# A change to a kernel

A Trainium2 kernel in Tile. Each change is traced through the code before it is run; then its result is given, and at the end why.

## The inputs

From the reference program:

~~~python
D_MODEL = 2048
BATCH = 1
SEQ = 512
DEPTH = 1
N_HEADS = 8
N_KV_HEADS = 2
HEAD_DIM = 128
ATTN_WIDTH = N_HEADS * HEAD_DIM
KV_WIDTH = N_KV_HEADS * HEAD_DIM
Q_BLOCK = 128
ROPE_THETA = 10000.0
ROPE_PAIRS = HEAD_DIM // 4
GRID_W = 64
LRU_WIDTH = D_MODEL // 2
LRU_BLOCKS = 8
LRU_BW = LRU_WIDTH // LRU_BLOCKS
LRU_C = 8.0
CONV_W = 4
CONV_PAD = (2, 1)
MIX_WIDTH = ATTN_WIDTH + LRU_WIDTH
IN_WIDTH = ATTN_WIDTH + 2 * KV_WIDTH + ATTN_WIDTH + 2 * LRU_WIDTH
SPLITS = (ATTN_WIDTH,
          ATTN_WIDTH + KV_WIDTH,
          ATTN_WIDTH + 2 * KV_WIDTH,
          2 * ATTN_WIDTH + 2 * KV_WIDTH,
          2 * ATTN_WIDTH + 2 * KV_WIDTH + LRU_WIDTH)
EPS = 1e-6
kernel_name = "hymba_griffin_axialrope_hybrid_block"
_drawn_inputs = setup_inputs
def setup_inputs(seed: int = 0) -> dict:
    key = jax.random.key(seed)
    ks = jax.random.split(key, 16)
    f32 = jnp.float32
    x = jax.random.normal(ks[0], (BATCH, SEQ, D_MODEL), f32)
    norm_w = 1.0 + 0.02 * jax.random.normal(ks[1], (D_MODEL,), f32)
    w_in = jax.random.normal(ks[2], (D_MODEL, IN_WIDTH), f32) * D_MODEL ** -0.5
    q_norm_w = 1.0 + 0.02 * jax.random.normal(ks[3], (HEAD_DIM,), f32)
    k_norm_w = 1.0 + 0.02 * jax.random.normal(ks[4], (HEAD_DIM,), f32)
    conv_w = jax.random.normal(ks[5], (CONV_W, 1, LRU_WIDTH), f32) * CONV_W ** -0.5
    conv_b = 0.01 * jax.random.normal(ks[6], (LRU_WIDTH,), f32)
    lru_wa = jax.random.normal(ks[7], (2, LRU_BLOCKS, LRU_BW, LRU_BW), f32) * LRU_BW ** -0.5
    lru_ba = 0.01 * jax.random.normal(ks[8], (2, LRU_WIDTH), f32)
    lru_wx = jax.random.normal(ks[9], (2, LRU_BLOCKS, LRU_BW, LRU_BW), f32) * LRU_BW ** -0.5
    lru_bx = 0.01 * jax.random.normal(ks[10], (2, LRU_WIDTH), f32)
    u = jax.random.uniform(ks[11], (2, LRU_WIDTH), f32, minval=0.9, maxval=0.999)
    a0 = u ** (1.0 / LRU_C)
    lru_lambda = jnp.log(a0) - jnp.log1p(-a0)
    attn_norm_w = 1.0 + 0.02 * jax.random.normal(ks[12], (ATTN_WIDTH,), f32)
    lru_norm_w = 1.0 + 0.02 * jax.random.normal(ks[13], (LRU_WIDTH,), f32)
    w_out = jax.random.normal(ks[14], (MIX_WIDTH, D_MODEL), f32) * MIX_WIDTH ** -0.5
    return {"x": x, "norm_w": norm_w, "w_in": w_in, "q_norm_w": q_norm_w, "k_norm_w": k_norm_w,
            "conv_w": conv_w, "conv_b": conv_b, "lru_wa": lru_wa, "lru_ba": lru_ba,
            "lru_wx": lru_wx, "lru_bx": lru_bx, "lru_lambda": lru_lambda,
            "attn_norm_w": attn_norm_w, "lru_norm_w": lru_norm_w, "w_out": w_out}
def setup_inputs(seed=0):
    import zlib
    import numpy as np
    out = dict(_drawn_inputs(seed))
    spreads = {}
    factors = {'norm_w': 3.044,
     'q_norm_w': 7.885,
     'k_norm_w': 7.817,
     'lru_ba': 54.462,
     'lru_bx': 42.226,
     'attn_norm_w': 31.492,
     'lru_norm_w': 29.702,
     'conv_b': 3.218}
    for name, (base, spread) in spreads.items():
        noise = np.random.default_rng([zlib.crc32(name.encode()), seed]).standard_normal(out[name].shape)
        drawn = base * np.exp(spread * noise) if base else spread * noise
        out[name] = __import__('jax').numpy.asarray(drawn.astype(out[name].dtype))
    for name, factor in factors.items():
        out[name] = (out[name] * factor).astype(out[name].dtype)
    return out
~~~

## The kernel

This version passes the check below. Parts that the changes do not touch are left out, as marked.

~~~python
from contextlib import ExitStack
import numpy as np
import concourse.bass as bass
import concourse.tile as tile
from concourse import mybir
from concourse._compat import with_exitstack
from concourse.masks import make_identity
F32 = mybir.dt.float32
F32R = mybir.dt.float32r
AF = mybir.ActivationFunctionType
ALU = mybir.AluOpType
AX = mybir.AxisListType
P = 128
SEQ = 512
DM = 2048
KT = DM // P
NT = SEQ // P
HD = 128
NH = 8
NKV = 2
G = NH // NKV
NB = 8
EPS = 1e-6
GRID_W = 64
ROPE_PAIRS = HD // 4
ROPE_THETA = 10000.0
LRU_K2, LRU_B4 = 12, 9
ATT_K2, ATT_B4 = 9, 9
AHEAD = 600
WARM, WARM2 = 13, 6
STEPS = 2
H = 256
C_Q, C_K, C_GA, C_XR, C_GL = 0, 1024, 1536, 2560, 3584
R_CW, R_CB, R_BA, R_BX, R_LAM, R_AN, R_LN, R_END = 0, 32, 40, 56, 72, 88, 96, 104
@with_exitstack
def hybrid_kernel(
    ctx: ExitStack,
    tc: tile.TileContext,
    x: bass.AP,
    norm_w: bass.AP,
    w_in: bass.AP,
    q_norm_w: bass.AP,
    k_norm_w: bass.AP,
    conv_w: bass.AP,
    conv_b: bass.AP,
    lru_wa: bass.AP,
    lru_ba: bass.AP,
    lru_wx: bass.AP,
    lru_bx: bass.AP,
    lru_lambda: bass.AP,
    attn_norm_w: bass.AP,
    lru_norm_w: bass.AP,
    w_out: bass.AP,
    rope: bass.AP,
    out: bass.AP,
):
    nc = tc.nc
    xf = x.rearrange("b s d -> (b s) d")
    of = out.rearrange("b s d -> (b s) d")
    pools, order = {}, {"left": [], "right": []}
    def opened(name, side):
        pools[name] = tc.alloc_tile_pool(name=name, bufs=1, side=side, reuse_waits="tile")
        order[side].append(name)
        return pools[name]
    def closed(*names):
        for name in names:
            for side in order.values():
                if side and side[-1] == name:
                    side.pop()
                    pools.pop(name).release()
    cp = opened("cp", "left")
    opened("wr", "left")
    opened("xw", "left")
    hring = opened("hq", "right").ring(8 * 2048, name="hring")
    aring = pools["hq"].ring(8 * 2048, name="aring")
    opened("lru", "right")
    ps = ctx.enter_context(tc.tile_pool(name="ps", bufs=4, space=bass.MemoryType.PSUM))
    cnt = [0]
    def nm(s):
        cnt[0] += 1
        return f"{s}_{cnt[0]}"
    def x2():
        return pools["xw"].tile([P, SEQ], F32R, tag="x2", bufs=32, name=nm("x2"))
    def work():
        return ("lru", LRU_K2, LRU_B4) if "lru" in pools else ("att", ATT_K2, ATT_B4)
    def k2(dt=F32, shape=(P, SEQ)):
        pool, n, _ = work()
        return pools[pool].tile(list(shape), dt, tag="k2", bufs=n, name=nm("k2"))
    def b4(dt=F32, shape=(P, 2, SEQ)):
        pool, _, n = work()
        return pools[pool].tile(list(shape), dt, tag="b4", bufs=n, name=nm("b4"))
    def ev():
        for pool, n in (("lru", 4), ("qkv", 8), ("fin", 4)):
            if pool in pools:
                return pools[pool].tile([P, SEQ], F32, tag="ev", bufs=n, name=nm("ev"))
    def pj():
        return ps.tile([P, SEQ], F32, tag="pj", name=nm("pj"))
    def mm():
        return ps.tile([P, SEQ], F32, tag="mm", name=nm("mm"))
    def const(shape, name, dt=F32):
        return cp.tile(list(shape), dt, tag=name, name=name)
    def f(ap):
        return ap.bitcast(F32)
    def mm3(acc, lh, ll, rh, rl, start, stop):
        nc.tensor.matmul(acc, lh, rh, start=start, stop=False)
        nc.tensor.matmul(acc, lh, rl, start=False, stop=False)
        nc.tensor.matmul(acc, ll, rh, start=False, stop=stop)
    ident = const([P, P], "ident")
    make_identity(nc, ident)
    ones = const([P, P], "ones")
    nc.gpsimd.memset(ones, 1.0)
    nhalf = const([P, 48], "nhalf")
    nc.gpsimd.memset(nhalf, -0.5)
    nw_st = const([KT, P], "nw_st")
    vec_st = const([R_END, P], "vec_st")
    def vec_load():
        for lo, src in (
            (R_CW, conv_w.rearrange("t o (n p) -> (t o n) p", p=P)),
            (R_CB, conv_b.rearrange("(n p) -> n p", p=P)),
# ... lines 120 to 124 left out
        ):
            nc.sync.dma_start(vec_st[lo : lo + src.shape[0], :], src)
    nw = const([P, KT], "nw")
    vec = const([P, R_END], "vec")
    def columns(dst, src):
        n = src.shape[0]
        pt = mm()
        nc.tensor.transpose(pt[:, :n], src, ident[:n, :n])
        with tc.high_priority():
            nc.vector.tensor_copy(dst, pt[:, :n])
    def v1(r):
        return vec[:, r : r + 1]
    def wraw(w, r0, c0, nk=1, queue=nc.sync):
        raw = pools["wr"].tile([P, 2, SEQ], F32, tag="wr", bufs=3, name=nm("wr"))
        src = w[r0 : r0 + 2 * P, c0 : c0 + SEQ].rearrange("(k p) e -> p k e", p=P)
        for k in range(nk):
            ks = slice(k * 2 // nk, (k + 1) * 2 // nk)
            queue.dma_start(raw[:, ks, :], src[:, ks, :])
            yield raw
    turn_of = [0]
    def wsplit(raw, k):
        turn_of[0] += k
        pool = pools["wx" if "wx" in pools and turn_of[0] % 2 else "xw"]
        hi = pool.tile([P, SEQ], F32R, tag="wh", bufs=4, name=nm("wh"))
        lo = pool.tile([P, SEQ], F32R, tag="wl", bufs=4, name=nm("wl"))
        nc.scalar.copy(hi, raw[:, k, :])
        nc.vector.tensor_sub(lo, raw[:, k, :], f(hi))
        return hi, lo
    def wload(w, r0, c0):
        with tc.high_priority(AHEAD):
            (raw,) = wraw(w, r0, c0)
            return [wsplit(raw, k) for k in range(2)]
    xh, xl = [None] * KT, [None] * KT
    ssq = const([P, NT, KT // 2], "ssq")
    def xload(c, nk=1):
        xc = b4(shape=(P, NT, 2 * P))
        for k in range(nk):
            ks = slice(k * 2 * P // nk, (k + 1) * 2 * P // nk)
            cs = slice(c * 2 * P + ks.start, c * 2 * P + ks.stop)
            nc.sync.dma_start(xc[:, :, ks], xf[:, cs].rearrange("(t p) d -> p t d", p=P))
            yield xc
    def xturn(xc, kk):
        pt = mm()
        for t in range(NT):
            ks = slice(kk % 2 * P, (kk % 2 + 1) * P)
            nc.tensor.transpose(pt[:, t * P : (t + 1) * P], xc[:, t, ks], ident)
        xh[kk], xl[kk] = x2(), x2()
        nc.scalar.activation(xh[kk], pt, AF.Identity, scale=nw[:, kk : kk + 1])
        nc.vector.scalar_tensor_tensor(
            xl[kk], pt, nw[:, kk : kk + 1], f(xh[kk]), op0=ALU.mult, op1=ALU.subtract
        )
    def xsquare(xc, c):
        for t in range(NT):
            nc.vector.scalar_tensor_tensor(
                xc[:, t, :], xc[:, t, :], 1.0, xc[:, t, :], op0=ALU.mult, op1=ALU.mult,
                accum_out=ssq[:, t, c : c + 1],
            )
    def xchunk(c):
        with tc.high_priority(AHEAD):
            (xc,) = xload(c)
        yield
        with tc.high_priority(AHEAD):
            for k in range(2):
                xturn(xc, 2 * c + k)
        xsquare(xc, c)
        yield
    def rsqrt_mean(dst, src, n, width):
        nc.gpsimd.tensor_scalar(dst, src, 1.0 / n, EPS, op0=ALU.mult, op1=ALU.add)
        nc.gpsimd.tensor_tensor(dst, dst, nhalf[:, :width], op=ALU.pow)
    rstd = const([P, NT], "rstd")
    rbc = const([P, SEQ], "rbc")
    def rows(dst, col, dg):
        for t in range(NT):
            nc.vector.tensor_scalar(dg[:, t, :], ident, col[:, t : t + 1], None, op0=ALU.mult)
        pb = mm()
        nc.tensor.matmul(pb, ones, dg.rearrange("p t q -> p (t q)"), start=True, stop=True)
        nc.vector.tensor_copy(dst, pb)
    def xstats():
        s = const([P, NT], "xsum")
        nc.vector.reduce_sum(s, ssq, axis=AX.X)
        rsqrt_mean(rstd, s, DM, NT)
        rows(rbc, rstd, k2(shape=(P, NT, P)))
    def proj_feat(c0, acc, first=None, given={}):
        acc += [pj() for _ in range(4)]
        for c in range(KT // 2):
            if c == 0 and first:
                for k, (wh, wl) in enumerate(first):
                    for j, (w, x_) in enumerate(((wh, xh), (wl, xh), (wh, xl))):
                        for e in range(4):
                            nc.tensor.matmul(
                                acc[e], w[:, e * P : (e + 1) * P], x_[k],
                                start=k == 0 and j == 0, stop=False,
                            )
                            if (j, e) in ((1, 1), (2, 3)):
                                yield c, 2 * k + j - 1
                        if (k, j) == (0, 0):
                            yield None
                continue
            ws = given[c] if c in given else wload(w_in, c * 2 * P, c0)
            for e in range(4):
                es = slice(e * P, (e + 1) * P)
                for k, (wh, wl) in enumerate(ws):
                    kk = 2 * c + k
                    mm3(acc[e], wh[:, es], wl[:, es], xh[kk], xl[kk], kk == 0, kk == KT - 1)
                yield c, e
    def tok_block(acc, w, r0, c0, lh, ll, nk):
        acc += [pj() for _ in range(NT)]
        for c in range(nk // 2):
            ws = wload(w, r0 + c * 2 * P, c0)
            for t in range(NT):
# ... lines 235 to 238 left out
                yield c, t
    def proj_tok(c0, acc):
        yield from tok_block(acc, w_in, 0, c0, xh, xl, KT)
    def weave(fill, chain):
        for n in chain:
            for _ in range(n):
                next(fill, None)
    def drain(fill):
        for _ in fill:
            pass
    c1 = const([P, 2 * NB], "c1")
    c2 = const([P, 2 * NB], "c2")
    def lru_consts():
        lam = vec[:, R_LAM : R_LAM + 2 * NB]
        w = 2 * NB
        a, y, s, s2, acc = (const([P, w], f"lc{j}") for j in range(5))
        nc.vector.tensor_scalar(a, lam, -1.0, None, op0=ALU.mult)
        nc.vector.tensor_tensor(a, a, lam, op=ALU.max)
        nc.scalar.activation(y, a, AF.Exp, scale=-1.0)
        nc.vector.tensor_scalar(s, y, 2.0, None, op0=ALU.add)
        nc.vector.reciprocal(s, s)
        nc.vector.tensor_mul(s, s, y)
        nc.vector.tensor_mul(s2, s, s)
        nc.vector.tensor_scalar(acc, s2, 1.0 / 17, 1.0 / 15, op0=ALU.mult, op1=ALU.add)
        for j in (13, 11, 9, 7, 5, 3, 1):
            nc.vector.tensor_mul(acc, acc, s2)
            nc.vector.tensor_scalar(acc, acc, 1.0 / j, None, op0=ALU.add)
        nc.vector.tensor_mul(acc, acc, s)
        nc.vector.tensor_scalar(a, lam, -1.0, 0.0, op0=ALU.mult, op1=ALU.max)
        nc.vector.scalar_tensor_tensor(a, acc, 2.0, a, op0=ALU.mult, op1=ALU.add)
        nc.vector.tensor_scalar(c1, a, -8.0, None, op0=ALU.mult)
        nc.vector.tensor_scalar(c2, a, -4.0, None, op0=ALU.mult)
    hp, ap_ = [None] * (NB // 2), [None] * (NH // 2)
    sums = {}
    def evac_bc(acc):
        res = []
        with tc.high_priority():
            for a in acc:
                e = ev()
                nc.vector.tensor_mul(e, a, rbc)
                res.append(e)
        return res
    def lru_half(half, acc):
        grs = []
        for n in range(4 * half, 4 * half + 4):
            gr = k2(shape=(P, 4, P))
            with tc.high_priority(AHEAD):
                nc.sync.dma_start(gr[:, 0:2, :], lru_wa[:, n].rearrange("d c e -> c d e"))
                nc.sync.dma_start(gr[:, 2:4, :], lru_wx[:, n].rearrange("d c e -> c d e"))
            grs.append(gr)
        xrs = evac_bc(acc)
        for b in range(0, 4, 2):
            bs = slice(b, b + 2)
            steps = ((6, 4, 8, 4), (10, 5, 8, 5))[half][bs]
            yield from lru_pair(4 * half + b, xrs[bs], grs[bs], steps, 99 if half and b else 0)
    def lru_pair(n0, xrs, grs, steps, rest):
        xcs, cs, rs, is_, ths = [], [], [], [], []
# ... lines 296 to 344 left out
        for b, n in enumerate((n0, n0 + 1)):
# ... lines 346 to 353 left out
            if b == 0:
                hp[n // 2] = hring.tile([P, 2, SEQ], F32, name=nm("hs"))
            nc.vector.tensor_add(hp[n // 2][:, b, :], i[:, 0, :], i[:, 1, :])
    def lru_squares():
        hsum = pools["rot"].tile([P, 2, SEQ], F32, tag="hsum", name="hsum")
        nc.scalar.activation(hsum, hp[0], AF.Square)
        for pair in hp[1:]:
            yield 2
            sq = pools["rot"].tile([P, 2, SEQ], F32, tag="hsq", bufs=1, name=nm("hsq"))
            nc.scalar.activation(sq, pair, AF.Square)
            nc.vector.tensor_add(hsum, hsum, sq)
        sums["l"] = [hsum[:, k, :] for k in range(2)]
    def rope_consts():
        rq, rk = (pools["rope"].tile([P, NT, 2, HD], F32, name=n, tag=n) for n in ("rq", "rk"))
        for dst, src, sc in ((rk, k_norm_w, 1.0), (rq, q_norm_w, HD**-0.5)):
            nc.sync.dma_start(dst, rope.rearrange("(t p) c d -> p t c d", p=P))
            wb = k2(shape=(P, 2, HD))
            nc.sync.dma_start(wb[:, 0, :], src[None, :].broadcast_to([P, HD]))
            if sc != 1.0:
                nc.vector.tensor_scalar(wb[:, 0, :], wb[:, 0, :], sc, None, op0=ALU.mult)
            nc.vector.tensor_copy(
                wb[:, 1, :].rearrange("p (a s d) -> p a s d", s=2, d=32),
                wb[:, 0, :].rearrange("p (a s d) -> p a s d", s=2, d=32)[:, :, ::-1, :],
            )
            for t in range(NT):
                nc.vector.tensor_mul(dst[:, t], dst[:, t], wb)
        return rq, rk
    def evac_tok(acc, tile_of):
        res = []
        with tc.high_priority():
            for t in range(NT):
                e = tile_of()
                nc.scalar.activation(e, acc[t], AF.Identity, scale=rstd[:, t : t + 1])
                res.append(e)
        return res
    def norm_rope(es, nh, tab):
        es = [e[:, : nh * HD].rearrange("p (h d) -> p h d", d=HD) for e in es]
        rs = []
        for e in es:
            r = pools["rot"].tile([P, nh], F32, tag=f"rr{nh}", bufs=NT, name=nm("rr"))
            for h in range(nh):
                sq = pools["rot"].tile([P, HD], F32, tag="sh", bufs=1, name=nm("sh"))
                nc.scalar.activation(sq, e[:, h, :], AF.Square, accum_out=r[:, h : h + 1])
            rsqrt_mean(r, r, HD, nh)
            rs.append(r)
        for t, (e, r) in enumerate(zip(es, rs)):
            sq = pools["rot"].tile([P, nh, HD], F32, tag="sq", bufs=2, name=nm("sq"))
            nc.vector.tensor_mul(e, e, r[:, :, None].broadcast_to([P, nh, HD]))
            for s in range(2):
                nc.vector.tensor_mul(
                    sq.rearrange("p h (a s d) -> p h a s d", s=2, d=32)[:, :, :, s, :],
                    e.rearrange("p h (a s d) -> p h a s d", s=2, d=32)[:, :, :, 1 - s, :],
                    tab[:, t, 1, :].rearrange("p (a s d) -> p a s d", s=2, d=32)[:, None, :, s, :]
                    .broadcast_to([P, nh, 2, 32]),
                )
            nc.vector.tensor_mul(e, e, tab[:, t, 0, :][:, None, :].broadcast_to([P, nh, HD]))
            nc.vector.tensor_add(e, e, sq)
        return es
# ... lines 412 to 414 left out
    def turn(rot, h):
        pt = mm()
        for t in range(NT):
            nc.tensor.transpose(pt[:, t * P : (t + 1) * P], rot[t][:, h, :], ident)
        return pt
    def split_ps(pt, hi, lo):
        nc.scalar.copy(hi, pt)
        nc.vector.tensor_sub(lo, pt, f(hi))
    def kv(es):
# ... lines 424 to 426 left out
        for t in range(NT):
            vv = es[t][:, NKV * HD :]
            vt = pools["qkv"].tile([P, 2, NKV * HD], F32R, tag="v", bufs=NT, name=nm("v"))
# ... lines 430 to 433 left out
        for h in range(NKV):
            yield (16, 4)[h]
            kt = pools["qkv"].tile([P, 2, SEQ], F32R, tag="kt", bufs=NKV, name=nm("kt"))
# ... lines 437 to 440 left out
        rows(gbc, r, pools["rope"].tile([P, NT, P], F32, tag="kv", bufs=NT, name=nm("kv")))
    def turned(rot, h):
        q = b4(F32R)
        split_ps(turn(rot, h), q[:, 0, :], q[:, 1, :])
        return q[:, 0, :], q[:, 1, :]
    def weights(q, g, t):
# ... lines 447 to 450 left out
        mx = pools["att"].tile([P, 1], F32, tag="mx", bufs=6, name=nm("mx"))
        nc.vector.tensor_reduce(mx, sc, axis=AX.X, op=ALU.max, negate=True)
        p = k2()
        sm = pools["att"].tile([P, 1], F32, tag="sm", bufs=6, name=nm("sm"))
# ... lines 455 to 458 left out
    def turn_weights(p, t, pth, ptl):
        tt = slice(t % 2 * P, (t % 2 + 1) * P)
        pt = mm()
        for s in range(NT):
            nc.tensor.transpose(pt[:, s * P : (s + 1) * P], p[:, s * P : (s + 1) * P], ident)
        p3 = pt.rearrange("p (s q) -> p s q", q=P)
        nc.scalar.copy(pth[:, :, tt], p3)
        nc.vector.tensor_sub(ptl[:, :, tt], p3, f(pth[:, :, tt]))
    def values(h, half, pth, ptl):
# ... lines 468 to 471 left out
        if half == 0 and h % 2 == 0:
            ap_[h // 2] = aring.tile([P, 2, SEQ], F32, name=nm("av"))
        av, asum = ap_[h // 2][:, h % 2, :], sums["a"]
        to = slice(half * 2 * P, (half + 1) * 2 * P)
        nc.vector.tensor_copy(av[:, to], o)
        if half == 1:
            if h == 0:
                nc.scalar.activation(asum, av, AF.Square)
            else:
                sq = k2()
                nc.scalar.activation(sq, av, AF.Square)
                nc.gpsimd.tensor_add(asum, asum, sq)
    def attention(rots):
        qs, ps_, pts = {h: turned(rots[0], h) for h in range(2)}, {}, {}
        yield 13
        last = NH * NT
        for i in range(last + 3):
            h, t = divmod(i, NT)
            if i < last:
                ps_[i] = weights(qs[h], h // G, t)
                if t == 0 and h + 2 < NH:
                    qs[h + 2] = turned(rots[(h + 2) // G], (h + 2) % G)
            j = i - 2
            if 0 <= j < last:
                h, t = divmod(j, NT)
                if t % 2 == 0:
                    pts[j // 2] = b4(F32R, (P, NT, 2 * P)), b4(F32R, (P, NT, 2 * P))
                turn_weights(ps_.pop(j), t, *pts[j // 2])
            j = i - 3
            if j >= 0 and j % 2 == 1:
                values(j // NT, j // 2 % 2, *pts.pop(j // 2))
            yield STEPS
    def gate(gs, pairs, row, sig):
        for e, g in enumerate(gs):
            if e == 0 or sig is not k2:
                ss = [sig() for _ in gs] if sig is k2 else [sig()]
                for s, src in zip(ss, gs if sig is k2 else [g]):
                    nc.scalar.activation(s, src, AF.Sigmoid)
            s = ss[e] if sig is k2 else ss[0]
            yield 4
            dst = pairs[e // 2][:, e % 2, :]
            nc.vector.scalar_tensor_tensor(g, g, v1(row + e), s, op0=ALU.mult, op1=ALU.mult)
            nc.vector.tensor_mul(dst, dst, g)
    def fin_s(shape=(P, SEQ)):
        return pools["fin"].tile(list(shape), F32, tag="s", bufs=2, name=nm("s"))
    def group_rstd(src, name, n):
        pr = mm()
        for t in range(NT):
            for k, part in enumerate(src):
                nc.tensor.matmul(
                    pr[:, t : t + 1], part[:, t * P : (t + 1) * P], ones[:, 0:1],
                    start=k == 0, stop=k == len(src) - 1,
                )
        r = const([P, NT], name)
        nc.vector.tensor_copy(r, pr[:, :NT])
        rsqrt_mean(r, r, n, NT)
        return r
    gbc = const([P, SEQ], "gbc")
    def normed(pair):
        nc.vector.tensor_mul(pair, pair, gbc[:, None, :].broadcast_to([P, 2, SEQ]))
    P1, Q6, Q5, Q7, P2, Q3, Q4 = (0, 0), (5, 5), (4, 3), (3, 4), (2, 2), (6, 1), (1, 6)
    def halves(t):
        return t.rearrange("p k (j e) -> p (k j) e", e=H)
    def combine(src, op):
        res = pools["fin"].tile([P, 4, H], F32, tag="t4", bufs=2, name=nm("t4"))
        a = nc.vector.tensor_tensor
        if op == ALU.add:
            a(res[:, 0:2], src[:, 1:3], src[:, 0:1].broadcast_to([P, 2, H]), op=op)
            a(res[:, 2], res[:, 0], src[:, 2], op=op)
            a(res[:, 3], res[:, 2], src[:, 3], op=op)
        else:
            a(res[:, 0:2], src[:, 0:1].broadcast_to([P, 2, H]), src[:, 1:3], op=op)
            a(res[:, 2], src[:, 1], res[:, 1], op=op)
            a(res[:, 3], src[:, 3], res[:, 2], op=op)
        return res
    def seven(src, op, hi, lo):
        src = halves(src)
        res = combine(src, op)
        for to, part in ((slice(0, 3), src[:, 1:4]), (slice(3, 7), res)):
            nc.scalar.copy(hi[:, to], part)
            nc.vector.tensor_sub(lo[:, to], part, f(hi[:, to]))
    def four(src, hi, lo):
        src = halves(src)
        nc.scalar.copy(hi, src)
        nc.vector.tensor_sub(lo, src, f(hi))
    def kept(pool, n=7):
        return [pool.tile([P, n, H], F32R, tag=t, bufs=1, name=t) for t in (nm("mh"), nm("ml"))]
    def wkept(n):
        i = turn_of[0] % 3
        turn_of[0] += 1
        pool = pools["out" if i else "fin"]
        return [
            pool.tile([P, 7, H], F32R, tag=f"{t}{i}", bufs=1, name=nm(t))[:, :n]
            for t in ("wh", "wl")
        ]
    def outputs(work):
        for c in range(DM // SEQ):
            xt, comb = (
                pools["out"].tile([P, NT, SEQ], F32, tag=t, bufs=1, name=nm(t)) for t in ("xt", "cb")
            )
            cs = slice(c * SEQ, (c + 1) * SEQ)
            rows_ = [slice(t * P, (t + 1) * P) for t in range(NT)]
            for t in range(NT):
                nc.sync.dma_start(xt[:, t], xf[rows_[t], cs])
            acc = {k: pj().rearrange("p (s e) -> p s e", e=H) for k in (P1, Q6, Q5, Q7)}
            own = [mm() for _ in range(NT)]
            fresh = set(acc) | set(range(NT))
            def mult(k, s, ah, al, a, bh, bl, b_, last):
                ts_ = slice(s * P, (s + 1) * P)
                if k in acc:
                    dst, bank = acc[k][:, s, :], k
                else:
                    bank = s if k == Q4 else 2 + s
                    dst = own[bank][:, H:] if k in (P2, Q4) else own[bank][:, :H]
                for lh, rh in ((ah, bh), (ah, bl), (al, bh)):
                    nc.tensor.matmul(
                        dst, lh[:, a, ts_], rh[:, b_, :], start=bank in fresh,
                        stop=last and s == 1 and rh is bh and lh is al, skip_group_check=True,
                    )
                    fresh.discard(bank)
            end = c == DM // SEQ - 1
            lasts = [pj()[:, :H], own[1][:, H:]] if end else []
            def whole(t, ah, al, bh, bl, last):
                ts_ = slice(t % 2 * P, (t % 2 + 1) * P)
                for half in range(2 if t == 1 and end else 1):
                    for k in range(2):
                        a, w = 2 * k + t // 2, slice(2 * k, 2 * k + 2)
                        dst = own[t].rearrange("p (j e) -> p j e", e=H)
                        if t == 1 and end:
                            dst, w = lasts[half], 2 * k + half
                        for j, (lh, rh) in enumerate(((ah, bh), (ah, bl), (al, bh))):
                            new = t == 1 and end and half == 0 and k == 0 and j == 0 and not last
                            nc.tensor.matmul(
                                dst, lh[:, a, ts_], rh[:, w], start=new,
                                stop=last and k == 1 and j == 2, skip_group_check=True,
                            )
            for i, (r0, A) in enumerate(mixed):
                with tc.high_priority(AHEAD):
                    (raw,) = wraw(w_out, r0, c * SEQ)
                    if i < 6:
                        bh, bl = wkept(7)
                        seven(raw, ALU.add, bh, bl)
                    else:
                        bh, bl = wkept(4)
                        four(raw, bh, bl)
                if c == 0:
                    next(work, None)
                    A = mixed[i][1]
                ah, al = A
                if i < 6:
                    for k in (P1, Q6, Q5, Q7, P2, Q3, Q4):
                        for s in range(2):
                            mult(k, s, ah, al, k[0], bh, bl, k[1], i == 5 and k in (P1, Q6, Q5, Q7))
                else:
                    for t in (2, 3, 0, 1):
                        whole(t, ah, al, bh, bl, i == 7)
                if i == 5:
                    with tc.high_priority(AHEAD):
                        def blk(i, j):
                            return comb[:, 2 * i : 2 * i + 2, j * H : (j + 1) * H]
                        v2 = fin_s((P, 2, H))
                        nc.scalar.copy(blk(1, 1), acc[P1])
                        nc.vector.tensor_sub(v2, acc[Q6], blk(1, 1))
                        nc.vector.tensor_add(blk(1, 0), acc[Q5], v2)
                        nc.vector.tensor_add(blk(0, 0), acc[Q7], blk(1, 0))
                        nc.vector.scalar_tensor_tensor(
                            blk(0, 1), acc[Q7], -1.0, v2, op0=ALU.mult, op1=ALU.subtract
                        )
                        nc.vector.tensor_add(xt, xt, comb)
            with tc.high_priority(AHEAD):
                parts = [(t, 0, SEQ, own[t]) for t in (2, 3, 0, 1)]
                if end:
                    parts[3:] = [(1, j * H, (j + 1) * H, lasts[j]) for j in range(2)]
                for t, e0, e1, src in parts:
                    nc.vector.tensor_add(xt[:, t, e0:e1], src, xt[:, t, e0:e1])
                    nc.sync.dma_start(
                        of[rows_[t], cs.start + e0 : cs.start + e1], xt[:, t, e0:e1]
                    )
    ctx.enter_context(tc.manual_schedule(engines={mybir.EngineType.PE}))
    a1, a2, a3, a4, a5 = [], [], [], [], []
    warm, wv = mm(), ones.bitcast(mybir.dt.bfloat16)
    def busy(n):
        for _ in range(n):
            nc.tensor.matmul(warm[:, : 2 * P], wv[:, :P], wv, start=True, stop=True)
    opened("rope", "left")
    busy(WARM)
    s1 = ExitStack()
    s1.enter_context(tc.manual_schedule(engines={mybir.EngineType.SP}))
    s2 = ExitStack()
    s2.enter_context(
        tc.manual_schedule(engines={mybir.EngineType.Activation, mybir.EngineType.DVE})
    )
    given = {}
    with tc.high_priority():
        xs, ws = xload(0, 2), wraw(w_in, 0, C_XR, 2, nc.scalar)
        xc, raw = next(xs), next(ws)
        nc.scalar.dma_start(nw_st, norm_w.rearrange("(k p) -> k p", p=P))
        next(xs), next(ws)
        table = const([P, 1], "table")
        nc.scalar.activation(table, ones[:, :1], AF.Exp)
        columns(nw, nw_st)
        first = [wsplit(raw, 0)]
        xturn(xc, 0)
        busy(WARM2)
    chunks = [xchunk(c) for c in range(1, KT // 2)]
    loads, turns = iter(chunks), iter(chunks)
    for step in proj_feat(C_XR, a1, first, given):
        if step is None:
            with tc.high_priority():
                first.append(wsplit(raw, 1))
                xturn(xc, 1)
            xsquare(xc, 0)
            next(next(loads), None)
            given[1] = wload(w_in, 2 * P, C_XR)
            continue
        c, e = step
        if (e == 0 or e == 2) and c:
            next(next(loads, iter(())), None)
        if (e, c) == (2, 0) or (e == 1 and c) or (e, c) in ((3, 1), (3, 2)):
            next(next(turns, iter(())), None)
        if (c, e) == (1, 2):
            given[2] = wload(w_in, 4 * P, C_XR)
# ... lines 694 to 697 left out
            columns(vec, vec_st)
        if (c, e) == (KT // 2 - 1, 0):
            with tc.high_priority():
                xstats()
    s1.close()
    lru_consts()
    fill = proj_feat(C_XR + SEQ, a2)
    weave(fill, lru_half(0, a1))
    drain(fill)
    rq, rk = rope_consts()
    kvs = []
    def kv_proj():
        yield from proj_tok(C_K, a3)
        kvs.extend(
            evac_tok(
                a3, lambda: pools["rope"].tile([P, SEQ], F32, tag="kv", bufs=NT, name=nm("kv"))
            )
        )
    weave(kv_proj(), lru_half(1, a2))
    closed("lru")
    opened("rot", "left")
    opened("qkv", "right")
    rots = []
    def q_proj(c0, acc):
        yield from proj_tok(c0, acc)
        rots.append(norm_rope(evac_tok(acc, ev), G, rq))
    def both():
        yield from q_proj(C_Q, a4)
        yield from q_proj(C_Q + SEQ, a5)
    fill = both()
    weave(fill, kv(kvs))
    drain(fill)
    closed("rot", "rope", "wx")
    sums["a"] = pools["qkv"].tile([P, SEQ], F32, tag="asum", name="asum")
    opened("att", "right")
    late = []
    def gates():
        todo = iter(())
        for n, (c0, row) in enumerate(((C_GL, R_LN), (C_GL + SEQ, R_LN + 4), (C_GA, R_AN))):
            acc, wait = [], 0
            for k, _ in enumerate(proj_feat(c0, acc)):
                if n == 0 and k >= 16 and k % 4 == 0:
                    normed(hp[k // 4 - 4])
                if wait == 0:
                    wait = next(todo, 99)
                wait -= 1
                yield
            if n < 2:
                todo = gate(evac_bc(acc), hp[2 * n : 2 * n + 2], row, k2)
            else:
                late.extend(evac_bc(acc))
    fill = gates()
    weave(fill, attention(rots))
    for _ in range(6):
        next(fill)
    r = group_rstd([sums["a"]], "r_a", NH * HD)
    closed("att", "qkv")
    opened("fin", "right")
    for _ in range(3):
        next(fill)
    rows(gbc, r, fin_s((P, NT, P)))
    mixed = [[(NH + 2 * q) * P, None] for q in range(4)] + [[2 * q * P, None] for q in range(4)]
    def build(i, pair, where, n=7):
        mixed[i][1] = hi, lo = where(n)
        if n == 7:
            seven(pair, ALU.subtract, hi, lo)
        else:
            four(pair, hi, lo)
    for q in range(4):
        for _ in range(2):
            next(fill, None)
        build(q, hp[q], lambda n: kept(pools["fin"]))
    drain(fill)
    def later():
        for pair in ap_[:2]:
            normed(pair)
        yield 6
        todo = gate(late, ap_[:2], R_AN, fin_s)
        for _ in range(3):
            yield next(todo)
        build(4, ap_[0], lambda n: [hring.tile([P, n, H], F32R, name=nm(t)) for t in ("mh", "ml")])
        yield from todo
        for pair in ap_[2:]:
            normed(pair)
    acc = []
    fill = proj_feat(C_GA + SEQ, acc)
    weave(fill, later())
    drain(fill)
    gs = evac_bc(acc)
    closed("xw")
    opened("out", "left")
    def last_gates():
        yield
        build(5, ap_[1], lambda n: kept(pools["out"]))
        yield
        todo = gate(gs, ap_[2:], R_AN + 4, fin_s)
        for _ in range(3):
            next(todo)
        yield
        build(6, ap_[2], lambda n: kept(pools["out"], n), 4)
        drain(todo)
        yield
        build(7, ap_[3], lambda n: kept(pools["out"], n), 4)
        yield
    outputs(last_gates())
    closed("out", "wr", "cp")
    closed("fin", "hq")
def _rope_table():
    s = np.arange(SEQ)
    row = (s // GRID_W).astype(np.float32)
    col = (s % GRID_W).astype(np.float32)
    ex = -np.arange(ROPE_PAIRS, dtype=np.float32) / np.float32(ROPE_PAIRS)
    inv = np.power(np.float32(ROPE_THETA), ex).astype(np.float32)
    ar, ac = row[:, None] * inv[None, :], col[:, None] * inv[None, :]
    cos = [np.cos(ar), np.cos(ar), np.cos(ac), np.cos(ac)]
    sin = [-np.sin(ar), np.sin(ar), -np.sin(ac), np.sin(ac)]
    return np.stack([np.concatenate(cos, 1), np.concatenate(sin, 1)], 1).astype(np.float32)
_INS = [
    "x", "norm_w", "w_in", "q_norm_w", "k_norm_w", "conv_w", "conv_b", "lru_wa", "lru_ba",
    "lru_wx", "lru_bx", "lru_lambda", "attn_norm_w", "lru_norm_w", "w_out",
]
def kernel(**inputs):
    import concourse.bacc as _bacc
    from concourse.bass_utils import run_bass_kernel_spmd as _run
    nc = _bacc.Bacc("TRN2", target_bir_lowering=False, num_devices=1, dynamic_dma_scratch_size=1024)
    arrays, args = {}, []
    given = [(name, np.ascontiguousarray(inputs[name])) for name in _INS]
    for name, a in given + [("rope", _rope_table())]:
        arrays[f"in_{name}_dram"] = a
        args.append(
            nc.dram_tensor(
                f"in_{name}_dram", a.shape, mybir.dt.from_np(a.dtype), kind="ExternalInput"
            ).ap()
        )
    args.append(nc.dram_tensor("out_0_dram", (1, SEQ, DM), F32, kind="ExternalOutput").ap())
    with tile.TileContext(nc) as tc:
        hybrid_kernel(tc, *args)
    r = _run(nc, [arrays], core_ids=[0])
    return r.results[0]["out_0_dram"]
~~~

## The check

Each version is built for the chip and then run in the instruction-level simulator with its race detector on. The run must end, and the outputs must be finite and agree with the reference within bounds. A version can fail by a data race, a semaphore race, a deadlock, NaN or inf, wrong values, a read of memory that it has not written, or a refusal by the build. The simulator fills memory that was never written with NaN and refuses most reads of bytes that still belong to an earlier tile. Tile gives a tile its slot at its first write; tiles of one tag take their slots in the order in which the code first writes them, while other ready work may be reordered; a deadlock over slots is found when the kernel is built.

## Change 1, to the kernel above

~~~diff
--- before.py
+++ after.py
@@ -75,6 +75,7 @@
     aring = pools["hq"].ring(8 * 2048, name="aring")
     opened("lru", "right")
     ps = ctx.enter_context(tc.tile_pool(name="ps", bufs=4, space=bass.MemoryType.PSUM))
+    dp = ctx.enter_context(tc.tile_pool(name="dp", bufs=1, space=bass.MemoryType.DRAM))
     cnt = [0]
     def nm(s):
         cnt[0] += 1
@@ -550,103 +551,198 @@
         for to, part in ((slice(0, 3), src[:, 1:4]), (slice(3, 7), res)):
             nc.scalar.copy(hi[:, to], part)
             nc.vector.tensor_sub(lo[:, to], part, f(hi[:, to]))
-    def four(src, hi, lo):
-        src = halves(src)
+    def kept(pool, n=7):
+        return [pool.tile([P, n, H], F32R, tag=t, bufs=1, name=t) for t in (nm("mh"), nm("ml"))]
+    mixed = [[(NH + 2 * q) * P, None] for q in range(4)] + [[2 * q * P, None] for q in range(4)]
+    NW, WF = 9, 3
+    wn = [0]
+    def operand(src):
+        i = wn[0] % NW
+        wn[0] += 1
+        pool = pools["fin" if i < WF else "out"]
+        hi, lo = (
+            pool.tile([P, SEQ], F32R, tag=f"{t}{i}", bufs=1, name=nm(t)) for t in ("oh", "ol")
+        )
         nc.scalar.copy(hi, src)
         nc.vector.tensor_sub(lo, src, f(hi))
-    def kept(pool, n=7):
-        return [pool.tile([P, n, H], F32R, tag=t, bufs=1, name=t) for t in (nm("mh"), nm("ml"))]
-    def wkept(n):
-        i = turn_of[0] % 3
-        turn_of[0] += 1
-        pool = pools["out" if i else "fin"]
-        return [
-            pool.tile([P, 7, H], F32R, tag=f"{t}{i}", bufs=1, name=nm(t))[:, :n]
-            for t in ("wh", "wl")
-        ]
+        return hi, lo
+    def load(src):
+        tag, n = ("rw", 6) if "out" in pools else ("wr", 3)
+        pool = pools["out" if "out" in pools else "wr"]
+        raw = pool.tile([P, SEQ], F32, tag=tag, bufs=n, name=nm(tag))
+        nc.sync.dma_start(raw, src)
+        return raw
+    def blk(i, k, j):
+        r0 = mixed[i][0] + k * P
+        return w_out[r0 : r0 + P, j * SEQ : (j + 1) * SEQ]
+    TA, TB, TC, TD = range(4)
+    tsum = [
+        [dp.tile([P, 2, SEQ], F32, tag=f"ts{c}{k}", bufs=1, name=nm("ts")) for k in range(4)]
+        for c in range(4)
+    ]
+    def sums_in_dram():
+        def two(c, k, j):
+            r0 = mixed[2 * c][0]
+            w = w_out[r0 : r0 + 4 * P, j * SEQ : (j + 1) * SEQ]
+            return w.rearrange("(n k p) e -> p k n e", k=2, p=P)[:, k]
+        def put(c, t, src):
+            nc.gpsimd.dma_start(tsum[c][t], src)
+        def add(c, t, src):
+            nc.gpsimd.dma_start(tsum[c][t], src, accum_op=ALU.add)
+        for c0 in (0, 2):
+            cs = (c0, c0 + 1)
+            for c in cs:
+                yield put(c, TA, two(c, 0, 1))
+                yield put(c, TB, two(c, 1, 0))
+            for c in cs:
+                yield add(c, TA, two(c, 0, 0))
+                yield add(c, TB, two(c, 0, 0))
+            for c in cs:
+                yield put(c, TC, tsum[c][TA])
+            for c in cs:
+                yield add(c, TC, two(c, 1, 0))
+            for c in cs:
+                yield put(c, TD, tsum[c][TC])
+            for c in cs:
+                yield add(c, TD, two(c, 1, 1))
+    def out_loads(g, second, i):
+        add = nc.vector.tensor_add
+        if g == 0:
+            t = [tsum[i // 2][k][:, i % 2, :] for k in range(4)]
+            for src in (
+                (blk(i, 1, 1), blk(i, 1, 0), t[TD]) if second else (blk(i, 0, 1), t[TC], t[TA], t[TB])
+            ):
+                yield load(src)
+        elif not second:
+            b12, b11, b21 = load(blk(i, 0, 3)), load(blk(i, 0, 2)), load(blk(i, 1, 2))
+            yield b12
+            add(b12, b12, b11)
+            kept_c[i] = aring.tile([P, SEQ], F32, name=nm("tc"))
+            add(kept_c[i], b12, b21)
+            add(b11, b11, b21)
+            yield kept_c[i]
+            yield b12
+            yield b11
+        else:
+            b22, b21 = load(blk(i, 1, 3)), load(blk(i, 1, 2))
+            yield b22
+            yield b21
+            add(kept_c[i], kept_c[i], b22)
+            yield kept_c[i]
+    kept_c = {}
+    PASS = (((0, "P1"), (5, "Q6"), (4, "Q5"), (3, "Q7")), ((2, "P2"), (6, "Q3"), (1, "Q4")))
+    TAIL = 2
+    def uses():
+        for g in range(2):
+            for second in range(2):
+                ops = len(PASS[second])
+                for i in range(8 - TAIL):
+                    for k in range(ops):
+                        yield g, second, k, i
+                for k in range(ops):
+                    for i in range(8 - TAIL, 8):
+                        yield g, second, k, i
+    order_ = list(uses())
+    ready, src_of, todo_ = {}, {}, [0]
+    def prepare(upto):
+        while todo_[0] < min(upto, len(order_)):
+            g, second, k, i = use = order_[todo_[0]]
+            todo_[0] += 1
+            if (g, second, i) not in src_of:
+                src_of[g, second, i] = out_loads(g, second, i)
+            ready[use] = operand(next(src_of[g, second, i]))
+    def residual(g):
+        xt = []
+        for t in range(NT):
+            xt.append(pools["out"].tile([P, 2 * SEQ], F32, tag="xt", bufs=NT, name=nm("xt")))
+            nc.sync.dma_start(xt[t], xf[t * P : (t + 1) * P, 2 * g * SEQ : 2 * (g + 1) * SEQ])
+        return xt
+    def store(g, t, j, part=slice(0, SEQ), queue=None):
+        cs = slice(j * SEQ + part.start, j * SEQ + part.stop)
+        os_ = slice(2 * g * SEQ + cs.start, 2 * g * SEQ + cs.stop)
+        (queue or nc.gpsimd).dma_start(of[t * P : (t + 1) * P, os_], xts[g][t][:, cs])
+    xts = {}
     def outputs(work):
-        for c in range(DM // SEQ):
-            xt, comb = (
-                pools["out"].tile([P, NT, SEQ], F32, tag=t, bufs=1, name=nm(t)) for t in ("xt", "cb")
-            )
-            cs = slice(c * SEQ, (c + 1) * SEQ)
-            rows_ = [slice(t * P, (t + 1) * P) for t in range(NT)]
-            for t in range(NT):
-                nc.sync.dma_start(xt[:, t], xf[rows_[t], cs])
-            acc = {k: pj().rearrange("p (s e) -> p s e", e=H) for k in (P1, Q6, Q5, Q7)}
-            own = [mm() for _ in range(NT)]
-            fresh = set(acc) | set(range(NT))
-            def mult(k, s, ah, al, a, bh, bl, b_, last):
-                ts_ = slice(s * P, (s + 1) * P)
-                if k in acc:
-                    dst, bank = acc[k][:, s, :], k
-                else:
-                    bank = s if k == Q4 else 2 + s
-                    dst = own[bank][:, H:] if k in (P2, Q4) else own[bank][:, :H]
-                for lh, rh in ((ah, bh), (ah, bl), (al, bh)):
+        bank, tmp, at = {}, {}, [0]
+        def take(key):
+            bank[key] = pj() if at[0] % 8 >= 4 else mm()
+            at[0] += 1
+            return bank[key]
+        def tm(tag, s):
+            tmp[tag, s] = fin_ev()
+            return tmp[tag, s]
+        def fin_ev():
+            return pools["fin"].tile([P, SEQ], F32, tag="ev", bufs=4, name=nm("ev"))
+        def done(g, name, s):
+            xt = xts[g]
+            b00, b01 = xt[s][:, :SEQ], xt[s][:, SEQ:]
+            b10, b11 = xt[2 + s][:, :SEQ], xt[2 + s][:, SEQ:]
+            v = nc.vector
+            if name == "P1":
+                nc.scalar.copy(tm("a", s), bank[name, s])
+            elif name == "Q6":
+                v.tensor_sub(tm("b", s), bank[name, s], tmp["a", s])
+                v.tensor_add(b11, b11, tmp["a", s])
+            elif name == "Q5":
+                v.tensor_add(tm("c", s), bank[name, s], tmp["b", s])
+                v.tensor_add(b10, b10, tmp["c", s])
+            elif name == "Q7":
+                v.tensor_add(tmp["c", s], bank[name, s], tmp["c", s])
+                v.tensor_add(tmp["b", s], bank[name, s], tmp["b", s])
+                v.tensor_add(b00, b00, tmp["c", s])
+                v.tensor_sub(b01, b01, tmp["b", s])
+                store(g, s, 0)
+            elif name == "P2":
+                v.tensor_add(b11, bank[name, s], b11)
+                store(g, 2 + s, 1)
+            elif name == "Q3":
+                v.tensor_add(b10, bank[name, s], b10)
+                store(g, 2 + s, 0, queue=nc.sync if g else None)
+            elif g == 0 or s == 0:
+                v.tensor_add(b01, bank[name, s], b01)
+                store(g, s, 1, queue=nc.sync if g else None)
+            else:
+                for h in range(2):
+                    hs = slice(h * H, (h + 1) * H)
+                    v.tensor_add(b01[:, hs], bank[name, s][h][:, :H], b01[:, hs])
+                    store(g, s, 1, hs, nc.sync)
+        def mult(use, s):
+            g, second, k, i = use
+            a, name = PASS[second][k]
+            ah, al = mixed[i][1]
+            bh, bl = ready[use]
+            ts_ = slice(s * P, (s + 1) * P)
+            last = g == 1 and name == "Q4" and s == 1
+            if i == 0:
+                bank[name, s] = [take((name, 2)), take((name, 3))] if last else take((name, s))
+            for h in range(2 if last else 1):
+                dst = bank[name, s][h][:, :H] if last else bank[name, s]
+                es = slice(h * H, (h + 1) * H) if last else slice(0, SEQ)
+                for j, (lh, rh) in enumerate(((ah, bh), (ah, bl), (al, bh))):
                     nc.tensor.matmul(
-                        dst, lh[:, a, ts_], rh[:, b_, :], start=bank in fresh,
-                        stop=last and s == 1 and rh is bh and lh is al, skip_group_check=True,
+                        dst, lh[:, a, ts_], rh[:, es], start=i == 0 and j == 0,
+                        stop=i == 7 and j == 2,
                     )
-                    fresh.discard(bank)
-            end = c == DM // SEQ - 1
-            lasts = [pj()[:, :H], own[1][:, H:]] if end else []
-            def whole(t, ah, al, bh, bl, last):
-                ts_ = slice(t % 2 * P, (t % 2 + 1) * P)
-                for half in range(2 if t == 1 and end else 1):
-                    for k in range(2):
-                        a, w = 2 * k + t // 2, slice(2 * k, 2 * k + 2)
-                        dst = own[t].rearrange("p (j e) -> p j e", e=H)
-                        if t == 1 and end:
-                            dst, w = lasts[half], 2 * k + half
-                        for j, (lh, rh) in enumerate(((ah, bh), (ah, bl), (al, bh))):
-                            new = t == 1 and end and half == 0 and k == 0 and j == 0 and not last
-                            nc.tensor.matmul(
-                                dst, lh[:, a, ts_], rh[:, w], start=new,
-                                stop=last and k == 1 and j == 2, skip_group_check=True,
-                            )
-            for i, (r0, A) in enumerate(mixed):
-                with tc.high_priority(AHEAD):
-                    (raw,) = wraw(w_out, r0, c * SEQ)
-                    if i < 6:
-                        bh, bl = wkept(7)
-                        seven(raw, ALU.add, bh, bl)
-                    else:
-                        bh, bl = wkept(4)
-                        four(raw, bh, bl)
-                if c == 0:
-                    next(work, None)
-                    A = mixed[i][1]
-                ah, al = A
-                if i < 6:
-                    for k in (P1, Q6, Q5, Q7, P2, Q3, Q4):
-                        for s in range(2):
-                            mult(k, s, ah, al, k[0], bh, bl, k[1], i == 5 and k in (P1, Q6, Q5, Q7))
-                else:
-                    for t in (2, 3, 0, 1):
-                        whole(t, ah, al, bh, bl, i == 7)
-                if i == 5:
-                    with tc.high_priority(AHEAD):
-                        def blk(i, j):
-                            return comb[:, 2 * i : 2 * i + 2, j * H : (j + 1) * H]
-                        v2 = fin_s((P, 2, H))
-                        nc.scalar.copy(blk(1, 1), acc[P1])
-                        nc.vector.tensor_sub(v2, acc[Q6], blk(1, 1))
-                        nc.vector.tensor_add(blk(1, 0), acc[Q5], v2)
-                        nc.vector.tensor_add(blk(0, 0), acc[Q7], blk(1, 0))
-                        nc.vector.scalar_tensor_tensor(
-                            blk(0, 1), acc[Q7], -1.0, v2, op0=ALU.mult, op1=ALU.subtract
-                        )
-                        nc.vector.tensor_add(xt, xt, comb)
-            with tc.high_priority(AHEAD):
-                parts = [(t, 0, SEQ, own[t]) for t in (2, 3, 0, 1)]
-                if end:
-                    parts[3:] = [(1, j * H, (j + 1) * H, lasts[j]) for j in range(2)]
-                for t, e0, e1, src in parts:
-                    nc.vector.tensor_add(xt[:, t, e0:e1], src, xt[:, t, e0:e1])
-                    nc.sync.dma_start(
-                        of[rows_[t], cs.start + e0 : cs.start + e1], xt[:, t, e0:e1]
-                    )
+            if i == 7:
+                done(g, name, s)
+        for n, use in enumerate(order_):
+            g, second, k, i = use
+            prepare(n + NW - 1)
+            if n == 0:
+                xts[0] = residual(0)
+            if use == (0, 1, 2, 7):
+                pass
+            if use == (1, 0, 0, 0):
+                xts[1] = residual(1)
+            if g == 0 and not second and k == 0:
+                next(work, None)
+            if i < 8 - TAIL:
+                for s in range(2):
+                    mult(use, s)
+            elif i == 7:
+                for s in range(2):
+                    for m in range(8 - TAIL, 8):
+                        mult((g, second, k, m), s)
     ctx.enter_context(tc.manual_schedule(engines={mybir.EngineType.PE}))
     a1, a2, a3, a4, a5 = [], [], [], [], []
     warm, wv = mm(), ones.bitcast(mybir.dt.bfloat16)
@@ -701,13 +797,19 @@
                 xstats()
     s1.close()
     lru_consts()
+    jobs = sums_in_dram()
     fill = proj_feat(C_XR + SEQ, a2)
     weave(fill, lru_half(0, a1))
     drain(fill)
     rq, rk = rope_consts()
     kvs = []
+    def paced(steps, n):
+        for k, step in enumerate(steps):
+            if k % n == n // 2:
+                next(jobs, None)
+            yield step
     def kv_proj():
-        yield from proj_tok(C_K, a3)
+        yield from paced(proj_tok(C_K, a3), 8)
         kvs.extend(
             evac_tok(
                 a3, lambda: pools["rope"].tile([P, SEQ], F32, tag="kv", bufs=NT, name=nm("kv"))
@@ -719,7 +821,7 @@
     opened("qkv", "right")
     rots = []
     def q_proj(c0, acc):
-        yield from proj_tok(c0, acc)
+        yield from paced(proj_tok(c0, acc), 8)
         rots.append(norm_rope(evac_tok(acc, ev), G, rq))
     def both():
         yield from q_proj(C_Q, a4)
@@ -736,6 +838,8 @@
         for n, (c0, row) in enumerate(((C_GL, R_LN), (C_GL + SEQ, R_LN + 4), (C_GA, R_AN))):
             acc, wait = [], 0
             for k, _ in enumerate(proj_feat(c0, acc)):
+                if k % 6 == 2:
+                    next(jobs, None)
                 if n == 0 and k >= 16 and k % 4 == 0:
                     normed(hp[k // 4 - 4])
                 if wait == 0:
@@ -756,13 +860,9 @@
     for _ in range(3):
         next(fill)
     rows(gbc, r, fin_s((P, NT, P)))
-    mixed = [[(NH + 2 * q) * P, None] for q in range(4)] + [[2 * q * P, None] for q in range(4)]
-    def build(i, pair, where, n=7):
-        mixed[i][1] = hi, lo = where(n)
-        if n == 7:
-            seven(pair, ALU.subtract, hi, lo)
-        else:
-            four(pair, hi, lo)
+    def build(i, pair, where):
+        mixed[i][1] = hi, lo = where(7)
+        seven(pair, ALU.subtract, hi, lo)
     for q in range(4):
         for _ in range(2):
             next(fill, None)
@@ -779,12 +879,15 @@
         yield from todo
         for pair in ap_[2:]:
             normed(pair)
+    drain(jobs)
     acc = []
     fill = proj_feat(C_GA + SEQ, acc)
     weave(fill, later())
     drain(fill)
     gs = evac_bc(acc)
-    closed("xw")
+    with tc.high_priority(AHEAD):
+        prepare(2)
+    closed("xw", "wr")
     opened("out", "left")
     def last_gates():
         yield
@@ -794,13 +897,16 @@
         for _ in range(3):
             next(todo)
         yield
-        build(6, ap_[2], lambda n: kept(pools["out"], n), 4)
+        build(6, ap_[2], lambda n: kept(pools["out"]))
         drain(todo)
         yield
-        build(7, ap_[3], lambda n: kept(pools["out"], n), 4)
+        build(7, ap_[3], lambda n: kept(pools["out"]))
         yield
-    outputs(last_gates())
-    closed("out", "wr", "cp")
+    with tc.manual_schedule(
+        engines={mybir.EngineType.Activation, mybir.EngineType.DVE, mybir.EngineType.SP}
+    ):
+        outputs(last_gates())
+    closed("out", "cp")
     closed("fin", "hq")
 def _rope_table():
     s = np.arange(SEQ)
~~~

### Trace

1. The hunks in order.
 - A DRAM pool `dp` is added.
 - `four` and `wkept` go. `kept` and `mixed` move up. `operand` (tags `oh0..8`, `ol0..8`: slots 0–2 in `fin`, 3–8 in `out`), `load` (tag `wr` or `rw`), `tsum`, `sums_in_dram`, `out_loads` (with `kept_c` in `aring`), `uses`, `prepare`, `residual`, `store` and a new `outputs` arrive.
 - `jobs` is stepped by `paced` and in `gates`, then drained.
 - `build` always makes seven planes.
 - `prepare(2)` runs before `closed("xw", "wr")`.
 - `outputs` runs under manual order for Activation, DVE and SP.

2. Are the weight sums the right ones? With halves B11, B12, B21, B22, the old `seven` with add gave b index 0=B12, 1=B21, 2=B22, 3=B11+B12, 4=B11+B21, 5=B11+B12+B21, 6=all four. The products were P1(a0,b0), Q6(a5,b5), Q5(a4,b3), Q7(a3,b4), P2(a2,b2), Q3(a6,b1), Q4(a1,b6). In DRAM, TA = `two(c,0,1)`+`two(c,0,0)` = B12+B11, TB = B21+B11, TC = TA+B21, TD = TC+B22. `out_loads` for g=0 yields B12, TC, TA, TB, then B22, B21, TD. This matches PASS order P1, Q6, Q5, Q7, then P2, Q3, Q4. The a indices in PASS (0,5,4,3 and 2,6,1) match too.

3. For g=1 the sums are made in place. `yield b12` lets `operand` read B12 before `add(b12, b12, b11)` is written. `kept_c[i]` becomes B11+B12+B21; `b11` becomes B11+B21. The yields are B12, three-sum, B11+B12, B11+B21. The second pass gives B22, B21, then `kept_c` plus B22. All agree.

4. Row indices: `mixed[0][0]`=8P and `mixed[1][0]`=10P, so `two(0,…)` covers rows 8P to 12P, with n selecting i%2. For c=2 the base is 0, covering i=4 and 5. `tsum[i // 2][k][:, i % 2, :]` reads the same n.

5. Recombination: the old code had v2=Q6−P1, block(1,0)=Q5+v2, block(0,0)=Q7+that, block(0,1)=−Q7−v2. New: a=P1, b=Q6−a, b11+=a, c=Q5+b, b10+=c, then c=Q7+c, b=Q7+b, b00+=c, b01−=b. P2, Q3, Q4 go to b11, b10, b01 as before. Blocks are now 512 columns wide, and `xt` holds 1024. Token tile s or 2+s is correct for 256-token halves. Each `store` follows the last add on its block; b00 is complete after Q7.

6. Are all left operands built in time? `next(work)` runs for g=0, first pass, k=0, at i=0 to 5 and then 6 and 7. Trip i=1 builds 5, i=2 steps the gate three times (elements 0 and 1 of the gate finished, so `ap_[2]` done), i=3 builds 6 and drains, i=4 builds 7. The first reads of `mixed[5]`, `[6]`, `[7]` come later. `mixed[0..4]` are built before `outputs`.

7. Operand slots: NW=9. At n, `prepare(n + 8)` makes operands through n+7, which takes the slot of n−2. Could n−2 still be unread in the delayed tail? At i=6, n−1 was the previous i=7 (or an ordinary i=5), so n−2 was multiplied. At i=7, n−2 is the previous k's i=7, or for k=0 the ordinary i=5, already multiplied. Every reuse therefore waits on an instruction written earlier.

8. `rw` has 6 slots. For g=1 the tail interleaves i=6 and 7, each holding b12, b11, b21: exactly six. Tiles of i=5 have had all their readers written by then. For the reuse of an `rw` slot, SP in program order waits on earlier ACT and DVE work. No cycle appears.

9. `ev` in `fin` has four slots. `gs` fills them, read by the gates at i≤3, before the first `tm`. Per first pass a0, a1, b0, b1, c0, c1 are made; c0 takes a0's slot after Q6's `v.tensor_add(b11, …)` has read it, c1 likewise.

10. `aring` holds 16384 bytes. Eight `kept_c` tiles of 2048 are live together at the end of the first g=1 pass: exactly 16384. The four `ap_` pairs were last read by builds written no later than i=4 of g=0 (`ap_[0]` before `outputs`).

11. PSUM: takes alternate four mm, four pj. The first pass uses 0–7 (all eight banks); the second 8–13; g=1 uses 14–21, then 22–28. Take 14 and 15 land on pj slots of 6 and 7 (Q7), 20 and 21 on those of 12 and 13, already read by `done`. Take 28 lands on that of 20. Each accumulation group has its own bank, so `start` clears nobody else's bits under the Trainium skill's zero-region rule on PSUM. The split last product uses two separate banks.

12. Space in the last phase, per partition:
 - `hq`: 32768.
 - `fin`: kept 57344 + s 4096 + ev 8192 + oh/ol 12288 + t4 8192 = 90112.
 - `out`: kept 43008 + oh/ol 24576 + rw 12288 + xt 16384 = 96256.
 - `cp`: large tiles ident 512, ones 512, nhalf 192, nw_st 512, vec_st 512, vec 416, rbc 2048, gbc 2048; with the small ones about 7552.

 The sum is 226688. The SBUF page gives 229376 active bytes; less the configured 1024 scratch is 228352. About 1.6 KiB remain. Constants in left-out lines could move this slightly; the visible ones fit.

13. DRAM sums: are accumulating DMAs ordered? The DMA page warns that an accumulate holds nothing between read and write, and that queues do not order DMAs. All accesses go through the `tsum` tiles, so the tile dependency tracking supplies semaphore waits: put TA, add TA, copy to TC, add TC, and so on. No index repeats within one DMA. Accumulate is issued from `nc.gpsimd`, as that page requires. With `drain(jobs)` all 32 steps are written before `prepare(2)` first reads `tsum`.

14. Is 1024 bytes of scratch enough for the gpsimd queue? At 16 bytes that is 64 descriptors in each ring partition. One put moves 256 runs of 2 KiB, 16 per engine plus one; a store has 8 plus one. These fit as counted; the Trainium skill does not say what the builder demands as a minimum.

15. Pool order: left is cp, wr, xw when `closed("xw", "wr")` runs, so both pop in turn; `out` then opens over `cp`. `prepare(2)` uses slots 0 and 1 in `fin` and loads through `wr`, still open. Removed names `four` and `wkept` have no remaining caller.

16. `xt` has four buffers. `residual(1)` is written after all g=0 stores, so its SP loads wait for gpsimd stores fed by earlier DVE work. All manual waits point backwards in the program.

17. Numerics: the last two blocks also use seven products now. Hi and lo splits are kept and the other six blocks already used this form, so the error growth should be modest.

18. No fault found. The riskiest access is the chain of accumulating DRAM DMAs, closed by the tracked `tsum` tiles; next is the tight `out` space, closed by the byte sum. The forecast is that it passes, with residual doubt on the scratch size and space.

Verdict before the run: it passes the check (chance of passing: 75 in 100).

### Result

The version passed the check. It also gave the right result on a Trainium2 chip.

## Why change 1 passed

A near version deadlocked:

~~~text
DeadlockException: Deadlock detected!
Tile wr_1227_5752 (needed by I-5754, InstDMACopy from kernel.py::629) is waiting for a slot of tag 'wr' of pool 'wr' (bufs=3); all of that tag's slots are held by wr_1222_5737, wr_1223_5738, wr_1226_5751.
If the tiles on a line above must be live at the same time, raise bufs= for their tag or give some of them another tag.
  line 952, in kernel: with tile.TileContext(nc) as tc:
~~~

From that version to this one (the hunks that bear on the fault; one other is left out):

~~~diff
--- before.py
+++ after.py
@@ -567,9 +567,13 @@
         nc.vector.tensor_sub(lo, src, f(hi))
         return hi, lo
-    def raw2():
-        return pools["wr"].tile([P, 2, SEQ], F32, tag="wr", bufs=3, name=nm("wr"))
-    def blk(i, k, j, n=1):
+    def load(src):
+        tag, n = ("rw", 6) if "out" in pools else ("wr", 3)
+        pool = pools["out" if "out" in pools else "wr"]
+        raw = pool.tile([P, SEQ], F32, tag=tag, bufs=n, name=nm(tag))
+        nc.sync.dma_start(raw, src)
+        return raw
+    def blk(i, k, j):
         r0 = mixed[i][0] + k * P
-        return w_out[r0 : r0 + P, j * SEQ : (j + n) * SEQ]
+        return w_out[r0 : r0 + P, j * SEQ : (j + 1) * SEQ]
     TA, TB, TC, TD = range(4)
     tsum = [
@@ -603,43 +607,26 @@
                 yield add(c, TD, two(c, 1, 1))
     def out_loads(g, second, i):
-        n, c = (i % 2, i // 2)
+        add = nc.vector.tensor_add
         if g == 0:
-            t = [tsum[c][k][:, n, :] for k in range(4)]
-            if not second:
-                for srcs in ((blk(i, 0, 1), t[TC]), (t[TA], t[TB])):
-                    raw = raw2()
-                    for k, src in enumerate(srcs):
-                        nc.sync.dma_start(raw[:, k], src)
-                    yield raw[:, 0]
-                    yield raw[:, 1]
-            else:
-                raw = raw2()
-                nc.sync.dma_start(raw.rearrange("p k e -> p (k e)"), blk(i, 1, 0, 2))
-                yield raw[:, 1]
-                yield raw[:, 0]
-                raw = raw2()
-                nc.sync.dma_start(raw[:, 0], t[TD])
-                yield raw[:, 0]
+            t = [tsum[i // 2][k][:, i % 2, :] for k in range(4)]
+            for src in (
+                (blk(i, 1, 1), blk(i, 1, 0), t[TD]) if second else (blk(i, 0, 1), t[TC], t[TA], t[TB])
+            ):
+                yield load(src)
         elif not second:
-            r1, r2 = raw2(), raw2()
-            r0 = mixed[i][0]
-            nc.sync.dma_start(
-                r1, w_out[r0 : r0 + 2 * P, 2 * SEQ : 3 * SEQ].rearrange("(k p) e -> p k e", p=P)
-            )
-            nc.sync.dma_start(r2[:, 0], blk(i, 0, 3))
-            yield r2[:, 0]
+            b12, b11, b21 = load(blk(i, 0, 3)), load(blk(i, 0, 2)), load(blk(i, 1, 2))
+            yield b12
+            add(b12, b12, b11)
             kept_c[i] = aring.tile([P, SEQ], F32, name=nm("tc"))
-            nc.vector.tensor_add(r2[:, 1], r2[:, 0], r1[:, 0])
-            nc.vector.tensor_add(kept_c[i], r2[:, 1], r1[:, 1])
+            add(kept_c[i], b12, b21)
+            add(b11, b11, b21)
             yield kept_c[i]
-            yield r2[:, 1]
-            nc.vector.tensor_add(r1[:, 0], r1[:, 0], r1[:, 1])
-            yield r1[:, 0]
+            yield b12
+            yield b11
         else:
-            raw = raw2()
-            nc.sync.dma_start(raw.rearrange("p k e -> p (k e)"), blk(i, 1, 2, 2))
-            yield raw[:, 1]
-            yield raw[:, 0]
-            nc.vector.tensor_add(kept_c[i], kept_c[i], raw[:, 1])
+            b22, b21 = load(blk(i, 1, 3)), load(blk(i, 1, 2))
+            yield b22
+            yield b21
+            add(kept_c[i], kept_c[i], b22)
             yield kept_c[i]
     kept_c = {}
@@ -900,6 +887,6 @@
     gs = evac_bc(acc)
     with tc.high_priority(AHEAD):
-        prepare(WF)
-    closed("xw")
+        prepare(2)
+    closed("xw", "wr")
     opened("out", "left")
     def last_gates():
~~~

The place where it could most easily have broken is the g=1 first pass. There `uses()` interleaves i=6 and i=7 through every k, so both generators keep their raw tiles live together.

The near version did `r1, r2 = raw2(), raw2()` on a tag of three slots. Two blocks need four tiles. The message fits: held are wr_1222, wr_1223 and wr_1226, and wr_1227 waits. One `nm` count runs through all names, so the gap 1224, 1225 is one `operand` pair. Likely 1222 and 1223 are r1 and r2 of i=6, and 1226 and 1227 those of i=7, stopped at `nc.sync.dma_start(r2[:, 0], blk(i, 0, 3))`. The later readers of i=6's tiles are written after the i=7 k=0 operand, and ACT, DVE and SP run in written order, so no slot can free.

The passing version loads single tiles through `("rw", 6) if "out" in pools`. Each block holds b12, b11 and b21: two blocks need six, and six exist. Closing `wr` gives back its 12288 bytes, which is what `rw` takes. The rule, that tiles live together need a slot each, comes from the message.

The trace in hindsight. Step 8 decided it: it counted three live tiles for each of i=6 and i=7 against six `rw` slots, and saw that i=5's readers are already written. Recounted and holding: the 32 DRAM steps, takes 0 to 28, 16384 bytes of `kept_c`, and 226688 bytes against 228352. Step 12 rested in part on left-out constants, and step 14 guessed that the 1024-byte scratch meets the builder's minimum; the pass settles both for this version. The chip result settles for that run that the accumulating DMAs of step 13 gave right sums.

To carry over. When generators that hold raw tiles across yields are interleaved under a fixed engine order, count the tiles live at once over all of them at the widest point and compare with `bufs` of their tag.
